# A change to a kernel

A Trainium2 kernel in Tile. Each change is traced through the code before it is run; then its result is given, and at the end why.

## The inputs

From the reference program:

~~~python
D_MODEL = 1024
BATCH = 1
SEQ = 512
DEPTH = 2
CHUNK = 64
N_A_LAYERS = max(1, DEPTH // 2)
N_B_LAYERS = DEPTH - N_A_LAYERS
A_HEADS = 16
A_HEAD_DIM = D_MODEL // A_HEADS
A_LEFT_CHUNKS = 8
A_BAND = (A_LEFT_CHUNKS + 1) * CHUNK
A_MAX_REL = 2 * CHUNK
B_HEADS = 16
B_NOPE_DIM = 64
B_ROPE_DIM = 32
B_V_DIM = 64
B_Q_LORA = 384
B_KV_LORA = 256
ROPE_THETA = 10000.0
Q_BLOCK = 128
FFN_DIM = 2816
CONV_WIDTH = 3
NORM_EPS = 1e-6
NEG_INF = -1e30
DEPTH_2 = 1
EPS = 1e-6
DA_HEADS = 8
DA_HEAD_DIM = 64
DA_WIDTH = DA_HEADS * 2 * DA_HEAD_DIM
ML_HEADS = 4
ML_WIDTH = D_MODEL
ML_HEAD_DIM = ML_WIDTH // ML_HEADS
CONV_WIDTH_2 = 4
D_FF = 2816
FFN_RES = 0.5
N_MOD = 9
_drawn_inputs = setup_inputs
def setup_inputs(seed=0):
    out = dict(first_inputs(seed))
    for name, value in second_inputs(seed + 1).items():
        if name != "x":
            out[name + "_2"] = value
    return out
def setup_inputs(seed=0):
    import zlib
    import numpy as np
    out = dict(_drawn_inputs(seed))
    spreads = {}
    factors = {'norm1_g': 8.0,
     'norm2_g': 5.805,
     'kv_mod_b': 8.0,
     'kv_norm_g': 8.0,
     'b_kv_lat_norm_g': 8.0,
     'b_q_norm_g': 8.0,
     'f_conv_b': 6.303,
     'final_g': 2.865,
     'lambda_q1_2': 45.939,
     'lambda_k1_2': 64.0,
     'lambda_q2_2': 14.592,
     'g_subln_2': 50.846,
     'conv_b_2': 8.0,
     'ml_skip_2': 95.714,
     'g_mlnorm_2': 79.021,
     'g_ff2_2': 11.09,
     'g_ff1_2': 5.992}
    for name, (base, spread) in spreads.items():
        noise = np.random.default_rng([zlib.crc32(name.encode()), seed]).standard_normal(out[name].shape)
        drawn = base * np.exp(spread * noise) if base else spread * noise
        out[name] = __import__('jax').numpy.asarray(drawn.astype(out[name].dtype))
    for name, factor in factors.items():
        out[name] = (out[name] * factor).astype(out[name].dtype)
    return out
~~~

## The kernel

This version passes the check below. Parts that the changes do not touch are left out, as marked.

~~~python
import math
from contextlib import ExitStack
import numpy as np
import concourse.bass as bass
import concourse.tile as tile
from concourse import mybir
from concourse.masks import make_identity
from concourse._compat import with_exitstack
F32 = mybir.dt.float32
F32R = mybir.dt.float32r
I32 = mybir.dt.int32
AF = mybir.ActivationFunctionType
ALU = mybir.AluOpType
PSUM = bass.MemoryType.PSUM
T = 512
P = 128
D = 1024
KD = 8
FF = 2816
KF = 22
CH = 64
NCH = T // CH
EPS = 1e-6
NEG = -1e30
BIG = 3.0e38
PARTS = [(0, 8), (8, 16), (16, 20)]
TAIL = 2
_COLS = [
# ... lines 29 to 36 left out
_OFF = {}
# ... lines 38 to 41 left out
NPAR = _n
def _blocks(w):
    k, n = w.shape
    return np.ascontiguousarray(
        w.reshape(k // P, P, n // P, P).transpose(2, 1, 0, 3).reshape(n // P, P, k)
    )
def _group(b, g):
    n, p, k = b.shape
    return np.ascontiguousarray(b.reshape(n // g, g, p, k).transpose(0, 2, 1, 3).reshape(n // g, p, g * k))
def _slab(w, cols, kts):
    k, n = w.shape
    a = w.reshape(k // P // kts, kts, P, n // cols, cols).transpose(3, 0, 2, 1, 4)
    return np.ascontiguousarray(a.reshape(n // cols, k // P // kts, P, kts * cols))
def _tail(w):
    return _group(_blocks(w[-TAIL * P:]), 4)
def _rows(w, k0, k1, g):
    return _group(_blocks(w[k0 * P:k1 * P]), g)
def _down(o, name, w):
    o[name + "0"] = _rows(w, 0, 8, 1)
    o[name + "1"] = _rows(w, 8, 16, 1)
    o[name + "2"] = _rows(w, 16, 20, 2)
    o[name + "t"] = _tail(w)
def _consts():
# ... lines 65 to 78 left out
    scanm = np.ascontiguousarray(np.stack([
        np.tile(np.where(first, 0.0, 1.0), (4, 1)), np.tile(np.where(first, NEG, 0.0), (4, 1)),
# ... lines 81 to 83 left out
    pl = np.zeros((4, 7, P), np.float32)
# ... lines 85 to 98 left out
def layout(i):
# ... lines 100 to 130 left out
    o["wkr"] = _blocks(np.tile(i["b_wkr"], (1, 4)))
# ... lines 132 to 159 left out
FULL = slice(0, T)
HALVES = (slice(0, T // 2), slice(T // 2, T))
class _Norm:
    def __init__(self, k, gs, sh):
        self.k, self.gs, self.sh = k, gs, sh
        self.accs = [k.tmp(tag="acc", bufs=3) for _ in range(2)]
        self.r, self.t = k.norm_tmps()
        self.u = [k.hl(k.gp, "u", 16) for _ in range(KD)]
    def stat(self, j, cs, fast=False):
        k = self.k
        if fast:
            ins = k.sq(self.accs[1], j, k.h[j], cs, first=j == 0)
        else:
            ins = k.sq(self.accs[j // 4], j, k.h[j], cs, eng=None if j // 4 else k.nc.gpsimd, first=j % 4 == 0)
        if j == 0 and cs.start == 0:
            k.lnexp(ins)
    def sums(self, cs):
        return self.k.colsum([(a, self.k.ones) for a in self.accs], cs)
    def apply(self, cs):
        k = self.k
        k.rsqrt(self.r, self.sums(cs), D, cs, self.t)
        self.write(cs)
    def write(self, cs):
        for j in range(KD):
            self.one(j, self.gs, cs)
    def one(self, j, gs, cs):
        k = self.k
        k.norm_mod(k.h[j], self.r, gs[:, j:j + 1], self.sh[:, j:j + 1], *self.u[j], cs,
                   k.nc.gpsimd if j % 2 else k.nc.vector)
class _Norm2(_Norm):
    def __init__(self, k, g, gs, sh):
        super().__init__(k, gs, sh)
        self.g = g
        self.gg = k.gp.tile([P, 8], F32, tag="gs", bufs=3, name="gg")
        k.nc.vector.tensor_tensor(self.gg, g, gs, ALU.mult)
        self.accs2 = [self.accs.pop(), k.tmp(tag="acc", bufs=3)]
        self.r1 = k.tmp(tag="rr", bufs=2)
    def stat(self, j, cs):
        k = self.k
        ins = k.sq(self.accs[0], j, k.h[j], cs, first=j == 0)
        if j == 0 and cs.start == 0:
            k.lnexp(ins)
        k.sq(self.accs2[j // 4], j, k.h[j], cs, self.g[:, j:j + 1], eng=None if j // 4 else k.nc.gpsimd,
             first=j % 4 == 0)
    def apply(self, cs):
        k, nc = self.k, self.k.nc
        ps = k.colsum([(a, k.epsones) for a in self.accs] + [(a, k.ones) for a in self.accs2], cs)
        k.rsqrt(self.r, ps, D, cs, self.t, eps=(k.eps2, EPS * EPS))
        for j in range(KD):
            self.one(j, self.gg, cs)
    def finish(self):
        k, nc = self.k, self.k.nc
        for cs in HALVES:
            k.rsqrt(self.r1, self.sums(cs), D, cs, self.t)
        for j in range(KD):
            h = k.h[j]
            nc.vector.scalar_tensor_tensor(h, h, self.g[:, j:j + 1], self.r1, ALU.mult, ALU.mult)
class _NormOut(_Norm):
    def __init__(self, k, g):
        self.k, self.g = k, g
        self.accs = [k.tmp(tag="acc", bufs=3) for _ in range(2)]
        self.r, self.t = k.norm_tmps()
    def write(self, cs):
        k, nc = self.k, self.k.nc
        for j in range(KD):
            h = k.h[j][:, cs]
            nc.vector.scalar_tensor_tensor(h, h, self.g[:, j:j + 1], self.r[:, cs], ALU.mult, ALU.mult)
            nc.sync.dma_start(k.out[j][:, cs], h)
class _K:
    def __init__(self, ctx, tc, a, out, dbg=None):
        self.tc, self.nc, self.a, self.out = tc, tc.nc, a, out
        self.dbg = dbg
        pool = lambda name, **k: ctx.enter_context(tc.tile_pool(name=name, bufs=1, **k))
        self.gp = pool("gp")
        self.ps = pool("ps", space=PSUM)
        self.dp = pool("dp", space=bass.MemoryType.DRAM)
        self.bg = []
    def col(self, name, j=0, n=1):
        return self.par[:, _OFF[name] + j: _OFF[name] + j + n]
    def tmp(self, shape=(P, T), dt=F32, tag="tmp", bufs=6):
        return self.gp.tile(list(shape), dt, tag=tag, bufs=bufs, name=tag)
    def pg(self, n=T, tag="g"):
        return self.ps.tile([P, n], F32, tag=tag, bufs={"g": 3, "s": 2, "t": 2, "o": 1}[tag], name="ps_" + tag)
    def wload(self, ap, n=1024):
        nc = self.nc
        r = self.gp.tile([P, 1024], F32, tag="wr", bufs=4, name="wr")
        nc.sync.dma_start(r[:, :n], ap)
        h = self.gp.tile([P, 1024], F32R, tag="wh", bufs=3, name="wh")
        l = self.gp.tile([P, 1024], F32R, tag="wl", bufs=3, name="wl")
        nc.scalar.copy(h[:, :n], r[:, :n])
        nc.vector.tensor_tensor(l[:, :n], r[:, :n], h[:, :n].bitcast(F32), ALU.subtract)
        return h, l
    def mm3(self, ps, wh, wl, xh, xl, start, stop):
        mm = self.nc.tensor.matmul
        mm(ps, wh, xh, start=start, stop=False)
        mm(ps, wh, xl, start=False, stop=False)
        mm(ps, wl, xh, start=False, stop=stop)
    def gemm(self, w, acts, off=0, tag="g"):
        ps = self.pg(tag=tag)
        n = len(acts)
        for k, (xh, xl) in enumerate(acts):
            s = slice(off + k * P, off + k * P + P)
            self.mm3(ps, w[0][:, s], w[1][:, s], xh, xl, k == 0, k == n - 1)
        return ps
    def split(self, src, h, l):
        self.nc.scalar.copy(h, src)
        self.nc.vector.tensor_tensor(l, src, h.bitcast(F32), ALU.subtract)
    def hl(self, pool, tag, bufs, src=None):
        h = pool.tile([P, T], F32R, tag=tag, bufs=bufs, name=tag + "h")
        l = pool.tile([P, T], F32R, tag=tag, bufs=bufs, name=tag + "l")
        if src is not None:
            self.split(src, h, l)
        return h, l
    def run_bg(self, n):
        for _ in range(min(n, len(self.bg))):
            self.bg.pop(0)()
    def sq(self, acc, j, src, cs=FULL, scale=1.0, eng=None, first=False):
        nc = self.nc
        if first:
            return nc.scalar.activation(acc[:, cs], src[:, cs], AF.Square, scale=scale)
        s = self.tmp(tag="sq", bufs=2)
        ins = nc.scalar.activation(s[:, cs], src[:, cs], AF.Square, scale=scale)
        (eng or nc.vector).tensor_tensor(acc[:, cs], acc[:, cs], s[:, cs], ALU.add)
        return ins
    def colsum(self, accs, cs=FULL, tag="s"):
        ps = self.pg(tag=tag)[:, :cs.stop - cs.start]
        for n, (acc, w) in enumerate(accs):
            self.nc.tensor.matmul(ps, w, acc[:, cs], start=n == 0, stop=n == len(accs) - 1)
        return ps
    def lnexp(self, ins):
        with self.tc.issue_after(ins.ins):
            self.preload = self.nc.scalar.preload_act_table_set("natural_log_exp_and_others")
    def rsqrt(self, r, ms, dim, cs, tmp, eps=None):
        nc = self.nc
        r, t = r[:, cs], tmp[:, cs]
        with self.tc.issue_after(self.preload.ins):
            nc.scalar.activation(r, ms, AF.Ln, bias=eps[0] if eps else self.eps, scale=1.0 / dim)
            nc.scalar.activation(r, r, AF.Exp, scale=-0.5)
        nc.vector.scalar_tensor_tensor(t, r, -0.5 / dim, r, ALU.mult, ALU.mult)
        nc.vector.scalar_tensor_tensor(t, ms, (eps[1] if eps else EPS) * dim, t, ALU.add, ALU.mult)
        nc.vector.scalar_tensor_tensor(r, t, 1.5, r, ALU.add, ALU.mult)
    def norm_tmps(self):
        return self.tmp(tag="rr", bufs=2), self.tmp(tag="nt", bufs=1)
    def norm_mod(self, src, r, gs, sh, h, l, cs=FULL, eng=None):
        nc = self.nc
        eng = eng or nc.vector
        t = self.tmp(tag="tn", bufs=2)[:, cs]
        nc.vector.scalar_tensor_tensor(t, src[:, cs], gs, r[:, cs], ALU.mult, ALU.mult)
# ... lines 308 to 330 left out
    def tail_weights(self, pool, tag, wname):
        nc = self.nc
        w = pool.tile([P, 4, 1024], F32R, tag=tag, name="tw")
        for q in range(2):
            r = self.gp.tile([P, 1024], F32, tag="wr", bufs=4, name="wr")
            nc.sync.dma_start(r, self.a[wname][q])
            self.split(r, w[:, q], w[:, 2 + q])
        return w
    def tail(self, tw, acts, gate, norm):
        for cs in HALVES:
            for j in range(8):
                ps = self.pg(tag="gsgtgstg"[j])[:, :T // 2]
                q, off = j // 4, (j % 4) * TAIL * P
                for k in range(TAIL):
                    s = slice(off + k * P, off + k * P + P)
                    self.mm3(ps, tw[:, q, s], tw[:, 2 + q, s], acts[k][0][:, cs], acts[k][1][:, cs],
                             k == 0, k == TAIL - 1)
                self.resid(j, ps, gate[:, j:j + 1], cs)
                norm.stat(j, cs)
            norm.apply(cs)
    def resid(self, j, ps, g, cs=FULL):
        self.nc.vector.scalar_tensor_tensor(self.h[j][:, cs], ps, g, self.h[j][:, cs], ALU.mult, ALU.add)
    def gemm_halves(self, ws, acts):
        pss = [self.pg() for _ in ws]
        for cs in HALVES:
            for w, ps in zip(ws, pss):
                for k, (xh, xl) in enumerate(acts):
                    s = slice(k * P, k * P + P)
                    self.mm3(ps[:, cs], w[0][:, s], w[1][:, s], xh[:, cs], xl[:, cs], k == 0, k == len(acts) - 1)
        return pss
    def gemv(self, j, cact, bias):
        nc = self.nc
        w = self.gp.tile([P, D], F32, tag="wr", bufs=4, name="wr")
        nc.sync.dma_start(w, self.a["mod"][j])
        nc.vector.tensor_tensor_reduce(w, w, cact, 1.0, 0.0, ALU.mult, ALU.add, accum_out=self.mods[:, j:j + 1])
        nc.vector.tensor_tensor(self.mods[:, j:j + 1], self.mods[:, j:j + 1], bias, ALU.add)
    def gain_scale(self, sc, g):
        nc = self.nc
        o = self.gp.tile([P, 8], F32, tag="gs", bufs=3, name="gs")
        nc.vector.scalar_tensor_tensor(o, sc, 1.0, g, ALU.add, ALU.mult)
        return o
    def softmax(self, pool, s, n, add, scale, pn):
        nc = self.nc
        st = self.gp.tile([P, 4], F32, tag="st", bufs=12, name="st")
        p = pool.tile([P, T], F32, tag="p", bufs=pn, name="p")
        nc.vector.tensor_tensor_reduce(p[:, :n], s[:, :n], add, -scale, BIG, ALU.add, ALU.min, accum_out=st[:, 0:1])
        nc.scalar.activation(p[:, :n], p[:, :n], AF.Exp, bias=st[:, 0:1], scale=-1.0, accum_out=st[:, 1:2])
        nc.vector.reciprocal(st[:, 2:3], st[:, 1:2])
        return p, st
    def head(self, pool, probs, v, m):
        nc = self.nc
        pth = pool.tile([P, 13, P], F32R, tag="pth", bufs=2, name="pth")
        ptl = pool.tile([P, 13, P], F32R, tag="ptl", bufs=2, name="ptl")
        for i in range(4):
            p = probs(i)
            t = self.pg(tag="t")
            for j in range(i + 1):
                nc.tensor.transpose(t[:, j * P:(j + 1) * P], p[:, j * P:(j + 1) * P], self.ident)
            sl = slice(i, 4 * i + 1, 3)
            self.split(t[:, :P * (i + 1)].rearrange("p (j q) -> p j q", q=P), pth[:, sl, :], ptl[:, sl, :])
        ps = self.pg(tag="o")
        o = ps[:m, :]
        for j in range(4):
# ... lines 394 to 396 left out
    def vsplit(self, pool, src):
        h = pool.tile([P, 4, P], F32R, tag="vs", bufs=4, name="vsh")
        l = pool.tile([P, 4, P], F32R, tag="vs", bufs=4, name="vsl")
        self.split(src, h, l)
        return h, l
    def pair_out(self, pool, dram, p, ps, e):
        if e == 0:
            self.o32 = pool.tile([P, T], F32, tag="o", bufs=2, name="o")
        self.nc.scalar.copy(self.o32[64 * e:64 * e + 64], ps[0:64, :])
        if e == 1 and p < 7:
            self.nc.sync.dma_start(dram[p], self.o32)
    def pairs_back(self, dram):
        oo = []
        for p in range(8):
            if p < 7:
                t = self.tmp(tag="tn", bufs=2)
                self.nc.sync.dma_start(t, dram[p])
            else:
                t = self.o32
            oo.append(self.hl(self.gp, "u", 16, t))
        return oo
    def build(self):
        nc, a, gp = self.nc, self.a, self.gp
        self.ones = gp.tile([P, P], F32, tag="ones", name="ones")
        nc.gpsimd.memset(self.ones, 1.0)
        self.onesr = gp.tile([P, P], F32R, tag="onesr", name="onesr")
        nc.vector.tensor_copy(self.onesr, self.ones)
        self.ident = gp.tile([P, P], F32, tag="ident", name="ident")
        make_identity(nc, self.ident)
        self.eps = gp.tile([P, 1], F32, tag="eps", name="eps")
        nc.gpsimd.memset(self.eps, EPS)
        self.eps2 = gp.tile([P, 1], F32, tag="eps2", name="eps2")
        nc.gpsimd.memset(self.eps2, EPS * EPS)
        self.epsones = gp.tile([P, P], F32, tag="epsones", name="epsones")
        nc.gpsimd.memset(self.epsones, EPS)
        self.par = gp.tile([P, NPAR], F32, tag="par", name="par")
        self.mods = gp.tile([P, 184], F32, tag="mods", name="mods")
        self.mask = gp.tile([P, T], F32, tag="mask", name="mask")
        nc.gpsimd.memset(self.mask, 0.0)
        nc.gpsimd.memset(self.mask[0:64, 448:512], NEG)
        self.h = [gp.tile([P, T], F32, tag=f"h{k}", name=f"h{k}") for k in range(KD)]
        with self.tc.tile_pool(name="ca", bufs=1) as ca:
            cact = self.c_act(ca, 0)
            nc.sync.dma_start(self.par[:, :56], a["par"][:, :56])
            for k in range(KD):
                nc.sync.dma_start(self.h[k][:, HALVES[0]], a["x"][k][:, HALVES[0]])
            m0, m1 = (lambda j: self.mods[:, 8 * j:8 * j + 8]), (lambda j: self.mods[:, 48 + 8 * j:56 + 8 * j])
            mk, ada = (lambda j: self.mods[:, 96 + 8 * j:104 + 8 * j]), (lambda j: self.mods[:, 112 + 8 * j:120 + 8 * j])
            norm = self.block_a(cact, m0)
            jobs = [(j, 0, "mod_b0") for j in range(40, 48)] + [(j, 96, "kv_mod_b") for j in range(96, 112)] + \
                   [(j, 48, "mod_b1") for j in range(48, 96)]
            self.bg = self.gemv_jobs(cact, jobs)
            with self.tc.tile_pool(name="pr", bufs=1) as pr:
                self.rope_tables(pr)
                norm = self.conv_ffn(0, norm, m0(5), 4, lambda: self.norm_of("kv_norm_g", mk(1), mk(0)))
                cact = self.c_act(ca, 1)
                norm = self.mla(norm, m1)
            self.bg = self.gemv_jobs(cact, [(j, 112, "b_ada") for j in range(112, 184)])
            norm = self.conv_ffn(1, norm, m1(5), 4, lambda: _Norm2(
                self, self.col("final_g", 0, 8), self.gain_scale(ada(1), self.col("g_ff1", 0, 8)), ada(0)))
        norm = self.swiglu("1", norm, ada(2), lambda: self.norm_of("g_mix", ada(4), ada(3)))
        norm = self.mix(norm, ada)
        self.swiglu("2", norm, ada(8), lambda: _NormOut(self, self.col("g_final", 0, 8)))
    def c_act(self, ca, j):
        nc = self.nc
        row = self.gp.tile([P, 1024], F32, tag="wr", bufs=4, name="crow")[0:1]
        nc.sync.dma_start(row, self.a["c"][j:j + 1, :])
        nc.scalar.activation(row, row, AF.Silu)
        c = ca.tile([P, D], F32, tag="cact", name="cact")
        for q in range(2):
            s = slice(q * 512, q * 512 + 512)
            ps = self.pg()
            nc.tensor.matmul(ps, self.ones[0:1, :], row[:, s], start=True, stop=True)
            nc.scalar.copy(c[:, s], ps)
        return c
    def gemv_jobs(self, cact, jobs):
        return [lambda j=j, j0=j0, b=b: self.gemv(j, cact, self.col(b, j - j0)) for j, j0, b in jobs]
    def norm_of(self, g, sc, sh):
        return _Norm(self, self.gain_scale(sc, self.col(g, 0, 8)), sh)
    def dump(self, name, tiles):
        if self.dbg and name in self.dbg:
            for k, t in enumerate(tiles):
                self.nc.sync.dma_start(self.dbg[name][k], t)
    def block_a(self, cact, m0):
        nc, a, gp = self.nc, self.a, self.gp
        gs = gp.tile([P, 8], F32, tag="gs", bufs=3, name="gs")
        norm = _Norm(self, gs, m0(0))
        u = norm.u
        with self.tc.tile_pool(name="pa", bufs=1) as pa:
            v32 = pa.tile([P, 4, 1024], F32, tag="v32", name="v32")
            def modulation(k):
                for j in (8 + k, k):
                    self.gemv(j, cact, self.col("mod_b0", j))
                nc.vector.scalar_tensor_tensor(gs[:, k:k + 1], self.mods[:, 8 + k:9 + k], 1.0,
                                               self.col("norm1_g0", k), ALU.add, ALU.mult)
            for cs in HALVES:
                for k in range(KD):
                    if cs.start:
                        nc.sync.dma_start(self.h[k][:, cs], a["x"][k][:, cs])
                    norm.stat(k, cs, fast=True)
                self.rsqrt(norm.r, self.colsum([(norm.accs[1], self.ones)], cs), D, cs, norm.t)
                if not cs.start:
                    modulation(0)
                    w = self.wload(a["wv"][0])
            nc.sync.dma_start(self.par[:, 56:], a["par"][:, 56:])
            banks = [self.pg(tag=c) for c in "gggsstto"]
            vps = [banks[2 * t:2 * t + 2] for t in range(4)]
            for k in range(KD):
                if k:
                    modulation(k)
                    w = self.wload(a["wv"][k])
                h, l = u[k]
                for q, cs in enumerate(HALVES):
                    norm.one(k, gs, cs)
                    for t in (2 * q, 2 * q + 1):
                        ts = slice(t * P, t * P + P)
                        for c in range(2):
                            ns = slice(c * 512, c * 512 + 512)
                            self.mm3(vps[t][c], h[:, ts], l[:, ts], w[0][:, ns], w[1][:, ns], k == 0, k == KD - 1)
            for t in range(4):
                for c in range(2):
                    cs = slice(c * 512, c * 512 + 512)
                    nc.scalar.copy(v32[:, t, cs], vps[t][c])
            self.bg = self.gemv_jobs(cact, [(j, 0, "mod_b0") for j in range(16, 40)])
            od = [self.dp.tile([P, T], F32, tag=f"oa{p}", name=f"oa{p}") for p in range(7)]
            for p in range(8):
                wq = self.wload(a["wqk"][2 * p])
                ps = self.gemm(wq, u)
                qh, ql = self.hl(pa, "q", 4)
                nc.scalar.activation(qh, ps, AF.Copy, scale=0.125)
                nc.vector.scalar_tensor_tensor(ql, ps, 0.125, qh.bitcast(F32), ALU.mult, ALU.subtract)
                wk = self.wload(a["wqk"][2 * p + 1])
                ps = self.gemm(wk, u)
                kh, kl = self.hl(pa, "k", 4, ps)
                v = self.vsplit(pa, v32[:, :, p * P:p * P + P])
                for e in range(2):
                    b = pa.tile([P, T], F32, tag="b", bufs=2, name="b")
                    nc.sync.dma_start(b, a["bias"][2 * p + e])
                    nc.gpsimd.memset(b[0:64, 448:512], NEG)
                    rs = slice(64 * e, 64 * e + 64)
                    def probs(i):
                        n = P * (i + 1)
                        s = self.pg(tag="s")
                        qs = slice(i * P, i * P + P)
                        self.mm3(s[:, :n], qh[rs, qs], ql[rs, qs], kh[rs, :n], kl[rs, :n], True, True)
                        pr, st = self.softmax(pa, s, n, b[:, 384 - P * i:512], 1.0, 4)
                        nc.vector.tensor_scalar(pr[:, :n], pr[:, :n], st[:, 2:3], None, ALU.mult)
                        return pr
                    self.pair_out(pa, od, p, self.head(pa, probs, [x[:, :, rs] for x in v], 64), e)
                self.run_bg(3)
            out = self.branch_out(pa, od, "wo", m0(2), lambda: self.norm_of("norm2_g0", m0(4), m0(3)))
        self.dump("ha", self.h)
        return out
    def branch_out(self, pool, od, w, gate, mk_norm):
        tw = self.tail_weights(pool, "v32", w + "t")
        oo = self.pairs_back(od)
        for j in range(8):
            x = self.wload(self.a[w][j], 768)
            self.resid(j, self.gemm(x, oo[:6]), gate[:, j:j + 1])
        norm = mk_norm()
        self.tail(tw, oo[6:], gate, norm)
        return norm
    def conv_ffn(self, l, norm, gate, nbg, mk_norm):
        nc, a, gp = self.nc, self.a, self.gp
        u = norm.u
        cw = lambda tap, j: self.col(f"cw{l}", 44 * tap + j)
        def hidden(pf, f, hid):
            ws = [self.wload(a[f"fin{l}"][f + KF * half]) for half in range(2)]
            pss = self.gemm_halves(ws, u) if f == 0 else None
            y = []
            for half in range(2):
                j = f + KF * half
                ps = pss[half] if pss else self.gemm(ws[half], u)
                t = pf.tile([P, T], F32, tag="cv", bufs=6, name="cv")
                nc.scalar.activation(t, ps, AF.Identity, bias=self.col(f"cb{l}", j), scale=cw(2, j))
# ... lines 572 to 581 left out
    def ffn(self, hidden, wd, gate, mk_norm):
        with self.tc.tile_pool(name="pf", bufs=1) as pf:
            for pi, (f0, f1) in enumerate(PARTS):
# ... lines 585 to 593 left out
                for j in range(8):
                    if j % g == 0:
                        w = self.wload(self.a[f"{wd}{pi}"][j // g])
                    self.resid(j, self.gemm(w, hid, (j % g) * n * P), gate[:, j:j + 1])
            self.run_bg(1000)
            norm = mk_norm()
            self.tail(tw, last, gate, norm)
        return norm
    def rope(self, pool, ps, cos, sin, h, l):
        nc = self.nc
        s = pool.tile([P, T], F32, tag="rt", bufs=2, name="rt")
        nc.vector.stream_shuffle(s, ps, [(j + 16) % 32 for j in range(32)])
        t = pool.tile([P, T], F32, tag="rt", bufs=2, name="rt")
        nc.vector.tensor_tensor(t, ps, cos, ALU.mult)
        nc.vector.tensor_tensor(s, s, sin, ALU.mult)
        nc.vector.tensor_tensor(t, t, s, ALU.add)
        self.split(t, h, l)
    def rope_tables(self, pr):
        nc, a = self.nc, self.a
        hpi = pr.tile([P, 1], F32, tag="hpi", name="hpi")
        nc.gpsimd.memset(hpi, math.pi / 2)
        sgn = pr.tile([P, 1], F32, tag="sgn", name="sgn")
# ... lines 616 to 619 left out
        self.cos = pr.tile([P, T], F32, tag="cos", name="cos")
        self.sin = pr.tile([P, T], F32, tag="sin", name="sin")
        with self.tc.tile_pool(name="pq", bufs=1) as pool:
            pi32 = pool.tile([P, T], I32, tag="pos", name="pos")
            nc.sync.dma_start(pi32, a["pos"].to_broadcast([P, T]))
            ang = pool.tile([P, T], F32, tag="ang", name="ang")
            nc.vector.tensor_copy(ang, pi32)
            nc.vector.tensor_scalar(ang, ang, self.col("inv_freq"), None, ALU.mult)
            n = pool.tile([P, T], F32, tag="n", name="n")
# ... lines 629 to 642 left out
    def mla(self, norm, m1):
        nc, a, gp = self.nc, self.a, self.gp
        with self.tc.tile_pool(name="pm", bufs=1) as pm:
# ... lines 646 to 649 left out
            for ps in self.gemm_halves(ws, u):
                t = pm.tile([P, T], F32, tag="k", bufs=4, name="lat")
                nc.scalar.copy(t, ps)
                ck32.append(t)
            w = self.wload(a["wkr"][0])
            psk = self.gemm(w, u)
            gs1 = self.gain_scale(m1(1), self.col("norm1_g1", 0, 8))
            u1 = [self.hl(gp, "u", 16) for _ in range(KD)]
# ... lines 658 to 661 left out
            for j in range(3):
                w = self.wload(a["wdq"][j])
                t = pm.tile([P, T], F32, tag="q", bufs=4, name="lat")
                nc.scalar.copy(t, self.gemm(w, u1))
                cq32.append(t)
            ck = self.latent_norm(ck32, 256, "lat_g")
            v32 = pm.tile([P, 4, 1024], F32, tag="v32", name="v32")
            for c in range(2):
                w = self.wload(a["wuv"][c])
                for t in range(4):
                    ts = slice(t * P, t * P + P)
                    ps = self.pg()
                    for k in range(2):
                        ks = slice(k * 512, k * 512 + 512)
                        self.mm3(ps, ck[k][0][:, ts], ck[k][1][:, ts], w[0][:, ks], w[1][:, ks], k == 0, k == 1)
                    cs = slice(c * 512, c * 512 + 512)
                    nc.scalar.copy(v32[:, t, cs], ps)
            cq = self.latent_norm(cq32, 384, "q_norm_g")
            scale = (64 + 32) ** -0.5
            od = [self.dp.tile([P, T], F32, tag=f"ob{p}", name=f"ob{p}") for p in range(7)]
            for p in range(8):
# ... lines 683 to 685 left out
                if p % 2 == 0:
                    wuq = self.wload(a["wuq"][p // 2], 768)
                    qr = self.hl(gp, "u", 16)
                    self.rope(pm, self.gemm(wqr, cq, 384 * ((p // 2) % 2)), cos, sin, *qr)
                kn = self.hl(pm, "k", 4, self.gemm(wuk, ck, 256 * (p % 4)))
                qn = self.hl(pm, "q", 4, self.gemm(wuq, cq, 384 * (p % 2)))
                v = self.vsplit(pm, v32[:, :, p * P:p * P + P])
                for e in range(2):
# ... lines 694 to 696 left out
                    def probs(i):
                        n = P * (i + 1)
                        s = self.pg(tag="s")
                        qs = slice(i * P, i * P + P)
                        self.mm3(s[:, :n], qn[0][rs, qs], qn[1][rs, qs], kn[0][rs, :n], kn[1][rs, :n], True, False)
                        self.mm3(s[:, :n], qr[0][rr, qs], qr[1][rr, qs], kr[0][rr, :n], kr[1][rr, :n], False, True)
                        pr, st = self.softmax(pm, s, n, self.mask[:, 384 - P * i:512], scale, 4)
                        nc.vector.tensor_scalar(pr[:, :n], pr[:, :n], st[:, 2:3], None, ALU.mult)
                        return pr
# ... lines 706 to 709 left out
    def swiglu(self, n, norm, gt, mk_norm):
        nc, a, gp = self.nc, self.a, self.gp
        u = norm.u
        hg = gp.tile([P, 8], F32, tag="hg", bufs=2, name="hg")
        nc.vector.tensor_scalar(hg, gt, 0.5, None, ALU.mult)
        def hidden(pf, f, hid):
            if f == 1 and isinstance(norm, _Norm2):
                norm.finish()
            ws = [self.wload(a[f"w{n}{c}"][f]) for c in "gu"]
            pss = self.gemm_halves(ws, u) if f == 0 else [self.gemm(w, u) for w in ws]
            t = pf.tile([P, T], F32, tag="cv", bufs=4, name="cv")
            nc.scalar.activation(t, pss[0], AF.Silu)
            nc.vector.tensor_tensor(t, pss[1], t, ALU.mult)
            hid.append(self.hl(pf, "hid", 24, t))
# ... lines 724 to 726 left out
    def mix(self, norm, ada):
        nc, a, gp = self.nc, self.a, self.gp
        u = norm.u
        with self.tc.tile_pool(name="px", bufs=1) as px:
            mg = self.diff(u, px)
            self.mlstm(u, mg)
            with self.tc.tile_pool(name="pt", bufs=1) as pt:
# ... lines 734 to 736 left out
                for j in range(8):
                    w = self.wload(a["wout"][j], 768)
                    self.resid(j, self.gemm(w, mm[:6]), gt[:, j:j + 1])
                norm = self.norm_of("g_ff2", ada(7), ada(6))
                self.tail(tw, mm[6:], gt, norm)
        self.dump("hx", self.h)
        return norm
    def mlstm(self, u, mg):
        nc, a, gp = self.nc, self.a, self.gp
        dram = {n: [self.dp.tile([P, T], F32, tag=f"{n}{j}", name=f"{n}{j}") for j in range(8)]
                for n in ("mv", "xc", "xs", "so", "sg", "y")}
        for n in ("mq", "mk"):
            dram[n] = [self.dp.tile([4, P, T], F32, tag=f"{n}{h}", name=f"{n}{h}") for h in range(4)]
        with self.tc.tile_pool(name="pl", bufs=1) as pl:
            plc = pl.tile([4, 7 * P], F32, tag="plc", name="plc")
            nc.sync.dma_start(plc, a["pl"])
            tri = pl.tile([P, P], F32, tag="tri", name="tri")
            nc.sync.dma_start(tri, a["tri"])
            slr = [pl.tile([P, T], F32, tag="slr", bufs=2, name="slr") for _ in range(2)]
            for q in range(2):
                nc.sync.dma_start(slr[q], a["slr"][q])
            brow = pl.tile([4, T], F32, tag="brow", name="brow")
            self.ml_prep(pl, u, dram, plc, slr, brow)
            self.ml_heads(pl, u, mg, dram, plc, tri, slr, brow)
    def ml_prep(self, pp, u, dram, plc, slr, b):
        nc, a = self.nc, self.a
        wr = self.gp.tile([P, 1024], F32, tag="wr", bufs=4, name="wif32")
# ... lines 764 to 767 left out
        wif = pp.tile([P, 24, 40], F32R, tag="wifr", name="wifr")
        nc.scalar.copy(wif, wif32)
        nc.vector.tensor_tensor(wif[:, :, 32:40], wif32[:, :, 32:40], wif[:, :, 0:8].bitcast(F32), ALU.subtract)
        big = lambda: pp.tile([P, T], F32, tag="stg", bufs=5, name="stg")
        gps = self.pg(tag="s")
        def conv(j):
            w = self.wload(a["wxm"][j])
            ps = self.gemm(w, u, tag="t")
            x = pp.tile([P, 4, T], F32R, tag="xs", bufs=4, name="xs")
            self.split(ps, x[:, 0], x[:, 1])
# ... lines 778 to 786 left out
        def project(h, xs):
            for ni, n in enumerate("vqk"):
                w = self.wload(a[f"wm{n}"][h], 512)
                for e in range(2):
                    ps = self.gemm(w, [x[n != "v"] for x in xs], 256 * e)
                    if n == "v":
                        t = big()
                        nc.scalar.copy(t, ps)
                        nc.sync.dma_start(dram["mv"][2 * h + e], t)
                        x = self.hl(pp, "qk", 6, t)
# ... lines 797 to 810 left out
        for j in range(8):
# ... lines 812 to 814 left out
            t = big()
            nc.scalar.activation(t, self.gemm(w, u), AF.Sigmoid)
            nc.sync.dma_start(dram["so"][j], t)
            x = big()
# ... lines 819 to 821 left out
    def ml_gates(self, pp, gps, plc, slr, b):
        nc, a = self.nc, self.a
        rows = [x[0:8, q] for x in [pp.tile([P, 4, T], F32, tag="xs", bufs=4, name="rows") for _ in range(2)]
                for q in range(4)]
        row = lambda name: rows.pop()
        gl = row("gl_")
        nc.scalar.copy(gl, gps[32:40, :])
        gt = row("gt")
        nc.vector.scalar_tensor_tensor(gt, gps[0:8, :], self.col("b_if")[0:8], gl, ALU.add, ALU.add)
# ... lines 831 to 846 left out
        sml = pp.tile([4, 32], F32, tag="sml", name="sml")
# ... lines 848 to 856 left out
        def spread():
            psd = self.pg(tag="t")
            nc.tensor.matmul(psd[:, 0:8], plc[:, 2 * P:3 * P], sml[:, 8:16], start=True, stop=True)
            dz = pp.tile([P, 24], F32, tag="dz", name="dz")
# ... lines 861 to 863 left out
            nc.vector.tensor_tensor_scan(dz[:, 17:24], dz[:, 8:15], dz[:, 0:7], 0.0, ALU.mult, ALU.add)
            ps = self.pg(tag="s")
            nc.tensor.matmul(ps, plc[:, 0:P], ig, start=True, stop=True)
            nc.vector.tensor_tensor(slr[0], ps, slr[0], ALU.add)
            ps = self.pg(tag="s")
            nc.tensor.matmul(ps, plc[:, P:2 * P], cm, start=True, stop=True)
            nc.vector.tensor_tensor(slr[1], ps, slr[1], ALU.add)
            nc.vector.tensor_tensor(c3(slr[1]), c3(slr[1]), dz[:, 16:24].unsqueeze(2).to_broadcast([P, 8, CH]), ALU.add)
        return spread
    def ml_heads(self, pl, u, mg, dram, plc, tri, slr, b):
        nc, a, gp = self.nc, self.a, self.gp
        def back(n, j):
            t = pl.tile([P, T], F32, tag="stg", bufs=5, name=n)
            nc.sync.dma_start(t, dram[n][j])
            return t
        def back4(n, h):
            t = pl.tile([P, 4, T], F32R, tag="xs", bufs=4, name=n)
            nc.gpsimd.dma_start(t, dram[n][h].rearrange("b p t -> p b t"))
            return [(t[:, e], t[:, 2 + e]) for e in range(2)]
        tiny = pl.tile([P, 1], F32, tag="tiny", name="tiny")
        nc.gpsimd.memset(tiny, 1e-36)
        lneps = pl.tile([P, 1], F32, tag="lneps", name="lneps")
        nc.gpsimd.memset(lneps, math.log(2 * EPS))
        def scores(h):
            ksl, qsl = back4("mk", h), back4("mq", h)
            x = pl.tile([P, 4, T], F32R, tag="xs", bufs=4, name="sw").rearrange("p a t -> p (a t)")
            x2 = pl.tile([P, T], F32R, tag="qk", bufs=6, name="sw2")
            sw = [(x[:, 0:512], x[:, 512:1024]), (x[:, 1024:1408], x[:, 1408:1792]),
                  (x2[:, 0:256], x2[:, 256:512]), (x[:, 1792:1920], x[:, 1920:2048])]
            hr = slice(32 * h, 32 * h + 10)
            for j in range(4):
                n = T - P * j
                js = slice(P * j, P * j + P)
                s = self.pg(tag="s")
                for e in range(2):
                    self.mm3(s[:, :n], ksl[e][0][:, js], ksl[e][1][:, js], qsl[e][0][:, P * j:], qsl[e][1][:, P * j:],
                             e == 0, e == 1)
                ar = self.pg(tag="t")
                nc.tensor.matmul(ar[:, :n], slr[0][hr, js], slr[1][hr, P * j:], start=True, stop=True)
                nc.vector.tensor_tensor(ar[:, :P], ar[:, :P], tri, ALU.add)
                wt = pl.tile([P, T], F32, tag="wt", bufs=2, name="wt")
                nc.scalar.activation(wt[:, :n], ar[:, :n], AF.Exp)
                nc.vector.scalar_tensor_tensor(wt[:, :n], s[:, :n], 1.0 / 16.0, wt[:, :n], ALU.mult, ALU.mult)
                self.split(wt[:, :n], *sw[j])
            return sw
        def values(h):
            v32 = [back("mv", 2 * h + e) for e in range(2)]
            vt = []
            for tp in range(2):
                ps = self.pg(tag="s")
                for t2 in range(2):
                    for e in range(2):
                        t = 2 * tp + t2
                        nc.tensor.transpose(ps[:, 256 * t2 + P * e:256 * t2 + P * e + P],
                                            v32[e][:, t * P:t * P + P], self.ident)
                vt.append(self.hl(pl, "qk", 6, ps))
            return vt
        def output(h, sw, vt):
            num = []
            for e in range(2):
                ps = self.pg()
                for j in range(4):
                    vs = slice(256 * (j % 2) + P * e, 256 * (j % 2) + P * e + P)
                    self.mm3(ps[:, P * j:], vt[j // 2][0][:, vs], vt[j // 2][1][:, vs], *sw[j], j == 0, j == 3)
                num.append(ps)
            den = self.pg(tag="o")
            for j in range(4):
                for q in range(2):
                    nc.tensor.matmul(den[:, P * j:], self.onesr, sw[j][q], start=j + q == 0, stop=j + q == 4)
            return num, den
        def normed(h, num, den):
            em = self.pg()
            nc.tensor.matmul(em, plc[:, (3 + h) * P:(4 + h) * P], b, start=True, stop=True)
            et = pl.tile([P, T], F32, tag="dt", bufs=1, name="et")
            ins = nc.scalar.activation(et, em, AF.Exp, bias=lneps, scale=2.0)
            if h == 0:
                self.lnexp(ins)
            acc = self.tmp(tag="acc", bufs=3)
            nc.scalar.activation(acc, den, AF.Square, scale=math.sqrt(2 * EPS))
            nc.vector.tensor_tensor(acc, acc, et, ALU.max)
            for e in range(2):
                self.sq(acc, e, num[e])
            r, t = self.norm_tmps()
            self.rsqrt(r, self.colsum([(acc, self.ones)], tag="o"), 256, FULL, t, eps=(tiny, 1e-36))
            y = []
            for e in range(2):
                j = 2 * h + e
                so, xs = back("so", j), back("xs", j)
                t = self.tmp(tag="tn", bufs=2)
                nc.vector.scalar_tensor_tensor(t, num[e], self.col("g_mlnorm", j), r, ALU.mult, ALU.mult)
                nc.vector.tensor_tensor(t, t, so, ALU.mult)
                nc.vector.tensor_tensor(t, t, xs, ALU.add)
                if h < 3:
                    nc.sync.dma_start(dram["y"][j], t)
                y.append(t)
            return y
        def gate(j):
            w = self.wload(a["wgb"][j])
            t = pl.tile([P, T], F32, tag="stg", bufs=5, name="sg")
            nc.scalar.copy(t, self.gemm(w, u))
            nc.sync.dma_start(dram["sg"][j], t)
        sw, vt = scores(0), values(0)
        for h in range(4):
            gate(2 * h)
            nxt = scores(h + 1) if h < 3 else None
            gate(2 * h + 1)
            o = output(h, sw, vt)
            if h < 3:
                vt = values(h + 1)
            y = normed(h, *o)
            sw = nxt
        ybs = [self.hl(gp, "u", 16, back("y", j)) for j in range(6)] + [self.hl(gp, "u", 16, t) for t in y]
        for js in ((0, 1, 2), (3, 4, 5), (6, 7)):
            ws = [self.wload(a["wpb"][j]) for j in js]
            pss = [self.pg() for _ in js]
            for ks in ((0, 6), (6, 8)):
                for w, ps in zip(ws, pss):
                    for k in range(*ks):
                        s = slice(k * P, k * P + P)
                        self.mm3(ps, w[0][:, s], w[1][:, s], *ybs[k], k == 0, k == 7)
            for j, ps in zip(js, pss):
                t = back("sg", j)
                nc.scalar.activation(t, t, AF.Sigmoid)
                nc.vector.tensor_tensor(t, ps, t, ALU.mult)
                nc.vector.tensor_tensor(mg[j], mg[j], t, ALU.add)
    def diff(self, u, px):
        nc, a, gp = self.nc, self.a, self.gp
        ya = []
        y32 = [px.tile([P, T], F32, tag="mg", bufs=8, name="y") for _ in range(8)]
        with self.tc.tile_pool(name="pd", bufs=1) as pd:
            cos = pd.tile([P, T], F32, tag="cos", name="cos")
            sin = pd.tile([P, T], F32, tag="sin", name="sin")
            nc.sync.dma_start(cos, a["ropec"][0])
            nc.sync.dma_start(sin, a["ropec"][1])
            lv = pd.tile([P, 4, 64], F32, tag="lv", name="lv")
            for j in range(4):
                nc.sync.dma_start(lv[:, j], a["lam"][j:j + 1, :].to_broadcast([P, 64]))
            lc = pd.tile([P, 4], F32, tag="lc", name="lc")
            for j in range(2):
                nc.vector.tensor_tensor_reduce(lv[:, 2 * j], lv[:, 2 * j], lv[:, 2 * j + 1], 1.0, 0.0, ALU.mult,
                                               ALU.add, accum_out=lc[:, j:j + 1])
            nc.scalar.activation(lc[:, 0:2], lc[:, 0:2], AF.Exp)
            nc.vector.tensor_tensor(lc[:, 2:3], lc[:, 1:2], lc[:, 0:1], ALU.subtract)
            nc.vector.tensor_scalar(lc[:, 2:3], lc[:, 2:3], -0.2, None, ALU.add)
            gsub = pd.tile([P, 1], F32, tag="gsub", name="gsub")
            nc.vector.tensor_scalar(gsub, self.col("g_subln"), 0.8, None, ALU.mult)
            for hd in range(8):
                if hd % 2 == 0:
                    ws = [self.wload(a["dv"][hd // 2, kk]) for kk in range(2)]
                    v32 = pd.tile([P, 4, 256], F32, tag="v32", bufs=1, name="v32")
                    for t in range(4):
                        ts = slice(t * P, t * P + P)
                        ps = self.pg()[:, :256]
                        for k in range(KD):
                            w, ks = ws[k // 4], slice((k % 4) * 256, (k % 4) * 256 + 256)
                            self.mm3(ps, u[k][0][:, ts], u[k][1][:, ts], w[0][:, ks], w[1][:, ks], k == 0, k == 7)
                        nc.scalar.copy(v32[:, t], ps)
                v = self.vsplit(pd, v32[:, :, (hd % 2) * P:(hd % 2) * P + P])
                qk = []
                for q in range(2):
                    w = self.wload(a["dqk"][2 * hd + q])
                    x = self.hl(pd, "qk", 6)
                    self.rope(pd, self.gemm(w, u), cos, sin, *x)
                    qk.append(x)
                (qh, ql), (kh, kl) = qk
                def probs(i):
                    n = P * (i + 1)
                    qs = slice(i * P, i * P + P)
                    pp = []
                    for c in range(2):
                        rs = slice(64 * c, 64 * c + 64)
                        s = self.pg(tag="s")
                        self.mm3(s[:, :n], qh[rs, qs], ql[rs, qs], kh[rs, :n], kl[rs, :n], True, True)
                        pp.append(self.softmax(pd, s, n, self.mask[:, 384 - P * i:512], 0.125, 4))
                    (p0, s0), (p1, s1) = pp
                    nc.vector.tensor_scalar(p0[:, :n], p0[:, :n], s0[:, 2:3], None, ALU.mult)
                    nc.vector.tensor_tensor(s1[:, 3:4], s1[:, 2:3], lc[:, 2:3], ALU.mult)
                    nc.vector.scalar_tensor_tensor(p0[:, :n], p1[:, :n], s1[:, 3:4], p0[:, :n], ALU.mult, ALU.add)
                    return p0
                ops = self.head(pd, probs, v, P)
                nc.scalar.copy(y32[hd], ops)
                sq = pd.tile([P, T], F32, tag="hn", bufs=2, name="hs")
                nc.scalar.activation(sq, ops, AF.Square)
                r = pd.tile([P, T], F32, tag="hn", bufs=2, name="hr")
                self.rsqrt(r, self.colsum([(sq, self.ones)], tag="o"), 128, FULL, sq)
                nc.vector.scalar_tensor_tensor(y32[hd], y32[hd], gsub, r, ALU.mult, ALU.mult)
            ga = [self.gemm(self.wload(a["wga"][j]), u) for j in range(2)]
            slots = [("qk", 6)] * 6 + [("vs", 4)] * 4 + [("p", 4)] * 4 + [("rt", 2)] * 2
            yas = []
            for j, y in enumerate(y32):
                h, l = [pd.tile([P, T], F32R, tag=t, bufs=n, name="yh") for t, n in slots[2 * j:2 * j + 2]]
# ... lines 1055 to 1057 left out
            for j in range(8):
                t = pd.tile([P, T], F32, tag="hn", bufs=2, name="sg")
                nc.scalar.activation(t, ga.pop(0), AF.Sigmoid)
                m = px.tile([P, T], F32, tag="mg", bufs=8, name="mg")
                nc.vector.tensor_tensor(m, self.gemm(self.wload(a["wpa"][j]), yas), t, ALU.mult)
                mg.append(m)
                if j < 6:
                    ga.append(self.gemm(self.wload(a["wga"][j + 2]), u))
        return mg
@with_exitstack
def body(ctx, tc, a, out, dbg=None):
    _K(ctx, tc, a, out, dbg).build()
def kernel(**inputs):
# ... lines 1071 to 1074 left out
    aps = {
        n: nc.dram_tensor(n, v.shape, mybir.dt.from_np(v.dtype), kind="ExternalInput").ap()
        for n, v in arrays.items()
    }
    out = nc.dram_tensor("out_0_dram", (KD, P, T), F32, kind="ExternalOutput").ap()
# ... lines 1080 to 1085 left out
~~~

## The check

Each version is built for the chip and then run in the instruction-level simulator with its race detector on. The run must end, and the outputs must be finite and agree with the reference within bounds. A version can fail by a data race, a semaphore race, a deadlock, NaN or inf, wrong values, a read of memory that it has not written, or a refusal by the build. The simulator fills memory that was never written with NaN and refuses most reads of bytes that still belong to an earlier tile. Tile gives a tile its slot at its first write; tiles of one tag take their slots in the order in which the code first writes them, while other ready work may be reordered; a deadlock over slots is found when the kernel is built.

## Change 1, to the kernel above

~~~diff
--- before.py
+++ after.py
@@ -239,7 +239,7 @@
     def tmp(self, shape=(P, T), dt=F32, tag="tmp", bufs=6):
         return self.gp.tile(list(shape), dt, tag=tag, bufs=bufs, name=tag)
     def pg(self, n=T, tag="g"):
-        return self.ps.tile([P, n], F32, tag=tag, bufs={"g": 3, "s": 2, "t": 2, "o": 1}[tag], name="ps_" + tag)
+        return self.ps.tile([P, n], F32, tag=tag, bufs={"g": 2, "s": 2, "t": 3, "o": 1}[tag], name="ps_" + tag)
     def wload(self, ap, n=1024):
         nc = self.nc
         r = self.gp.tile([P, 1024], F32, tag="wr", bufs=4, name="wr")
@@ -499,7 +499,7 @@
                     modulation(0)
                     w = self.wload(a["wv"][0])
             nc.sync.dma_start(self.par[:, 56:], a["par"][:, 56:])
-            banks = [self.pg(tag=c) for c in "gggsstto"]
+            banks = [self.pg(tag=c) for c in "ggssttto"]
             vps = [banks[2 * t:2 * t + 2] for t in range(4)]
             for k in range(KD):
                 if k:
@@ -973,7 +973,7 @@
             y = normed(h, *o)
             sw = nxt
         ybs = [self.hl(gp, "u", 16, back("y", j)) for j in range(6)] + [self.hl(gp, "u", 16, t) for t in y]
-        for js in ((0, 1, 2), (3, 4, 5), (6, 7)):
+        for js in ((0, 1), (2, 3), (4, 5), (6, 7)):
             ws = [self.wload(a["wpb"][j]) for j in js]
             pss = [self.pg() for _ in js]
             for ks in ((0, 6), (6, 8)):
~~~

### Trace

1. The diff, hunk by hunk.
- Hunk 1, `pg`: PSUM tag "g" goes from 3 slots to 2 and tag "t" from 2 to 3. The total is 2+2+3+1 = 8 tiles of `[P, 512]` fp32, 2 KiB each per partition.
- Hunk 2, `block_a`: `banks` is drawn from "ggssttto", which regroups `vps`.
- Hunk 3, `ml_heads`: the `wpb` projection runs in groups of two, which touches `ws` (tags "wh", "wl") and `pss` (tag "g").

2. PSUM space. The Trainium skill, "PSUM — Partial Sum Buffer", gives 8 banks of 2 KiB per partition. Eight tiles fill exactly 16 KiB, so the pool fits.

3. `banks` in `block_a`. All eight tiles accumulate from k=0 to k=7 and are live together. The string holds 2 g, 2 s, 3 t and 1 o, equal to the new `bufs`. The earlier `colsum` tiles on "s" are released after `rsqrt`, and the g tiles of `c_act` after their `nc.scalar.copy`; neither depends on `vps`. Every bank gets a slot.

4. The regrouped `js` loop. `pss = [self.pg() for _ in js]` now holds two g tiles, each accumulating k=0..7 with start at k==0 and stop at k==7. Trips (0,1) through (6,7) cover j=0..7. Each tile is released by `nc.vector.tensor_tensor(t, ps, t, ALU.mult)`, which does not depend on the next trip. Two `ws` pairs fit in `bufs=3`.

5. Are three g tiles needed at once in `ml_heads`? At h=0:
- `gate(0)` and `gate(1)` each take a g tile through `gemm` and free it at `nc.scalar.copy(t, self.gemm(w, u))`.
- `output` runs `ps = self.pg()` for e=0 and e=1, so `num[0]` and `num[1]` hold both g slots. `den` is on "o".
- `values(1)` uses "s".
- `normed` opens with `em = self.pg()`, default tag "g", first written by `nc.tensor.matmul(em, plc[...], b, ...)`. This is the third g tile, written after both `num` tiles in code order, so it needs one of them released.

6. When is `num[e]` released? Its last reader is `nc.vector.scalar_tensor_tensor(t, num[e], self.col("g_mlnorm", j), r, ALU.mult, ALU.mult)`, which reads `r`. The chain back from `r`:
- `r` comes from `self.rsqrt(r, self.colsum([(acc, self.ones)], tag="o"), ...)`.
- `acc` is updated by `nc.vector.tensor_tensor(acc, acc, et, ALU.max)`.
- `et` comes from `nc.scalar.activation(et, em, AF.Exp, ...)`.
- `em` needs the g slot.

So `em` waits for a `num` release, and both releases wait for `r`, which waits for `em`. No reordering opens this cycle, because the first writes within tag "g" keep code order and `em` cannot be placed ahead of `num`. Three slots allowed `num[0]`, `num[1]` and `em` together; two do not. The cycle forms at h=0 and again at h=1, 2 and 3.

7. The same question for the end of `diff`, which runs earlier. `ga = [self.gemm(...) for j in range(2)]` takes both g slots. At j=0, `ga.pop(0)` is read by the Sigmoid into `t`, which frees one slot. The `wpa` gemm takes it and is freed by the multiply into `m`, after which the appended `ga[2]` takes it. At j=1, `ga[1]` is read and freed before the next `wpa` gemm needs a slot. A middle trip repeats this with one `ga` tile pending. At j=6 and j=7 nothing is appended. Two slots suffice on the printed lines.

8. Some of the remaining g users.
- `gemm_halves(ws, u)`: two tiles in `swiglu`, freed by the Silu and the multiply; two in `conv_ffn`.
- `tail`: `"gsgtgstg"[j]` takes g at j=0, 2, 4 and 7, each freed by its own `resid`.
- `diff` and `mla` `v32` loops: one tile at a time, freed by `nc.scalar.copy`.
- `mla`: `psk` holds one g slot until a reader that is not printed.
- The length of `ws` in `mla`, the tails of `hidden`, `project` and `conv`, and the middle of `ffn` are left out and are not judged.

9. Tag "t" gains a slot. `head`, `scores`, `conv` and `spread` each write a t tile before reading it, so an extra bank adds only slack.

10. Weighing. The three hunks fit the banks and handle the two places where the old count of 3 was spelled out. The `em` tile in `normed` still needs a third g slot while `num[0]` and `num[1]` wait on its result. This cycle is certain on every schedule and rests on printed lines alone. A slot deadlock is found when the kernel is built, so it should come before any simulated value or race. The forecast is a deadlock.

Verdict before the run: it deadlocks (chance of passing: 2 in 100).

### Result

The version deadlocked.

~~~text
DeadlockException: Deadlock detected!
Tile wh_19165 (needed by I-19167, InstTensorCopy from kernel.py::249) is waiting for a slot of tag 'wh' (without tag= or offset=, a tile's tag is its name) of pool 'gp' (bufs=3); all of that tag's slots are held by wh_18834, wh_18934, wh_19065.
Tile ps_g_18791 (needed by I-18792, InstMatmult from kernel.py::936) is waiting for a slot of tag 'g' of pool 'ps' (bufs=2); all of that tag's slots are held by ps_g_18734, ps_g_18747.
Tile wr_19485 (needed by I-19486, InstDMACopy from kernel.py::246) is waiting for a slot of tag 'wr' (without tag= or offset=, a tile's tag is its name) of pool 'gp' (bufs=4); all of that tag's slots are held by wr_19163, wr_19294, wr_19328, wr_19479.
Tile wt_19143 (needed by I-19144, InstActivation from kernel.py::905) is waiting for a slot of tag 'wt' (without tag= or offset=, a tile's tag is its name) of pool 'pl' (bufs=2); all of that tag's slots are held by wt_19113, wt_19128.
If the tiles on a line above must be live at the same time, raise bufs= for their tag or give some of them another tag.
  line 1080, in kernel: with tile.TileContext(nc) as tc:
~~~

## Trying a fix

Steps 5 and 6 found this fault: ps_g_18791 is `em`, while ps_g_18734 and ps_g_18747 are the two `num` tiles holding both g slots. The repair gives `em` another bank; tag "t" already has the slot that g lost.

~~~diff
--- before.py
+++ after.py
@@ -933,5 +933,5 @@
             return num, den
         def normed(h, num, den):
-            em = self.pg()
+            em = self.pg(tag="t")
             nc.tensor.matmul(em, plc[:, (3 + h) * P:(4 + h) * P], b, start=True, stop=True)
             et = pl.tile([P, T], F32, tag="dt", bufs=1, name="et")
~~~

`em` now follows the `ar` tiles of the next head's `scores`, which do not depend on `normed`, and it is freed by the Exp into `et`. The `num` tiles can then finish on two g slots, before the next `gate` asks for one. PSUM stays at eight banks. The remaining risk is a second g shortage after the heads or in left-out lines; the printed `wpb`, `mix` and `swiglu` loops need at most two, so a pass is likely. Chance of passing: 90 in 100.

The patched version passed the check.

The run confirms that two g slots serve the whole kernel once `em` is on "t"; the patched version was not run on a chip. The patch cures the fault for the check and keeps all three hunks of the change. It gives up part of the slot that "t" gained, since `em` now shares that tag with the `ar` tiles of `scores`. With both g slots held by `num`, the next `gate` gemm still waits for a release in `normed`.

## Why change 1 failed

The rule that decides the case comes from the slot allocation and the code: tiles of one tag that must be live together cannot outnumber `bufs`, and first writes within a tag keep code order. The two `num` tiles and `em` make 2 + 1 = 3 against 2 slots. Before the change, `"g": 3` gave `em` its slot, and nothing else protected these lines.

On a chip. The build stops while the instructions are being ordered, so no program exists and nothing reaches a chip.

The trace in hindsight. Steps 5 and 6 decided it, and both hold. The result settles the doubt left in step 8 over `ws` and `psk` in `mla` and over the left-out lines: the patched version keeps `"g": 2` and passes, so those places fit two slots, as does the `ga` loop of step 7. Step 8 rested on left-out lines and said so. The trace named no second fault, and the run showed none.

To carry over. When a change lowers `bufs` for a tag, in PSUM or in SBUF, go through every allocation under that tag, default-tag calls such as `self.pg()` included, and count the tiles still held at its first write. If the held tiles fill the new count and their last readers depend on the new tile's result, the build deadlocks.
